# A change to a kernel

A Trainium2 kernel in raw Bass. Each change is traced through the code before it is run; then its result is given, and at the end why.

## The inputs

From the reference program:

~~~python
D_MODEL = 1024
BATCH = 1
SEQ = 256
DEPTH = 2
CHUNK = 64
MEM_LEN = 256
Q_BLOCK = 128
N_MIXERS = 2
DA_HEADS = 6
DA_HEAD_DIM = 64
DA_WIDTH = DA_HEADS * 2 * DA_HEAD_DIM
HG_HEADS = 6
HG_KEY_DIM = 128
HG_VAL_DIM = 128
HG_KEY_WIDTH = HG_HEADS * HG_KEY_DIM
HG_VAL_WIDTH = HG_HEADS * HG_VAL_DIM
MEM_HEADS = 4
MEM_HEAD_DIM = 64
MEM_WIDTH = MEM_HEADS * MEM_HEAD_DIM
MIX_WIDTH = DA_WIDTH + MEM_WIDTH
D_FF_DENSE = 2816
N_EXPERTS = 8
TOP_K = 2
D_FF_EXPERT = 3584
EPS = 1e-6
MASK_VALUE = -1e30
N_A = (DEPTH + 1) // 2
N_B = DEPTH // 2
F32 = jnp.float32
DEPTH_2 = 1
D_MIX = D_MODEL
GLA_HEADS = 4
GLA_DV = (D_MIX // 2) // GLA_HEADS
GLA_DK = GLA_DV // 2
GLA_GATE_RANK = 16
GLA_TAU = 16.0
GLA_CHUNK = 64
MOBA_HEADS = 8
MOBA_HD = (D_MIX - GLA_HEADS * GLA_DV) // MOBA_HEADS
MOBA_BLOCK = 256
MOBA_TOPK = 3
MOBA_QCHUNK = 8
REL_BUCKETS = 32
REL_MAX_DIST = 128
D_FF = 4 * D_MODEL
N_ADA = 6
GLA_QK_W = GLA_HEADS * GLA_DK
GLA_V_W = GLA_HEADS * GLA_DV
D_IN = sum(IN_WIDTHS)
def setup_inputs(seed=0):
    out = dict(first_inputs(seed))
    for name, value in second_inputs(seed + 1).items():
        if name != "x":
            out[name + "_2"] = value
    return out
def setup_inputs(seed=0):
    import zlib
    import numpy as np
    out = dict(_drawn_inputs(seed))
    spreads = {}
    factors = {'a_lam_k1': 3.059,
     'a_lam_q2': 3.217,
     'a_subln': 6.119,
     'a_mem_norm': 8.0,
     'b_norm_mix': 4.196,
     'b_out_norm': 8.0,
     'b_mem_norm': 8.0,
     'dense_norm': 4.298,
     'b_gla_gate_2': 3.188,
     'g_gla_out_2': 3.45,
     'moe_norm': 8.0}
    for name, (base, spread) in spreads.items():
        noise = np.random.default_rng([zlib.crc32(name.encode()), seed]).standard_normal(out[name].shape)
        drawn = base * np.exp(spread * noise) if base else spread * noise
        out[name] = __import__('jax').numpy.asarray(drawn.astype(out[name].dtype))
    for name, factor in factors.items():
        out[name] = (out[name] * factor).astype(out[name].dtype)
    return out
~~~

## The kernel

This version passes the check below. Parts that the changes do not touch are left out, as marked.

~~~python
from contextlib import ExitStack
import numpy as np
import concourse.bass as bass
from concourse import mybir
F32 = mybir.dt.float32
F32R = mybir.dt.float32r
BF16 = mybir.dt.bfloat16
I32 = mybir.dt.int32
U32 = mybir.dt.uint32
ALU = mybir.AluOpType
ACT = mybir.ActivationFunctionType
AX = mybir.AxisListType
P = 128
SEQ = 256
TILES = SEQ // P
D = 1024
# ... lines 17 to 58 left out
STAGES = ["prep", "memory", "a_in", "diff", "a_mem", "a_out", "dense", "b_in", "hgrn", "b_mem", "b_out",
          "route", "experts", "ada", "in_2", "gla", "moba", "out_2", "ff_2", "final"]
# ... lines 61 to 69 left out
        c[:, C_TREE + (level + 1) * P:C_TREE + (level + 2) * P] = (t == s + 1) & (s % 2 == 0)
    for tile in range(TILES):
        q, k = tile * P + a[:, None], np.arange(SEQ)[None, :]
        c[:, C_DIST + tile * SEQ:C_DIST + (tile + 1) * SEQ] = abs(q - k)
        c[:, C_MASK + tile * SEQ:C_MASK + (tile + 1) * SEQ] = np.where(k // CHUNK <= q // CHUNK, 0.0, MASKED)
    e = np.arange(EXPERTS)
    c[:, C_BEFORE:] = (e[None, :] < e[:, None]).astype(np.float32).reshape(1, -1)
    n = np.arange(2 * SEQ) - (SEQ - 1)
    exact = BUCKETS // 2
    ratio = np.maximum(n, 1).astype(np.float32) / exact
    large = exact + (np.log(ratio) / np.float32(np.log(MAX_DIST / exact)) * (BUCKETS - exact)).astype(np.int32)
    bucket = np.where(n < exact, n, np.minimum(large, BUCKETS - 1))
    b = np.zeros((BUCKETS + 1, 2 * SEQ), np.float32)
    b[:BUCKETS] = (np.arange(BUCKETS)[:, None] == bucket[None, :]) & (n >= 0)[None, :] & (n < SEQ)[None, :]
    b[BUCKETS] = np.where((n < 0) | (n >= SEQ), MASKED, 0.0)
    return c, b
class Signals:
    def __init__(self, who, semaphore, numbers):
        self.who, self.semaphore, self.numbers = who, semaphore, numbers
        self.name, self.sem, self.n = None, None, 0
    def stage(self, name):
        self.name = f"{self.who}_{name}"
        self.sem, self.n = self.semaphore(self.name), 0
    def __call__(self, *label):
        self.n += 1
        if label:
            assert label not in self.numbers, label
            self.numbers[label] = (self.name, self.n)
        return self.sem
    def also(self, *label):
        self.numbers[label] = (self.name, self.n)
    def last(self):
        return self.sem, self.n
def program(nc, A, consts, buckets, out, semaphores, numbers, known, stages, capacity):
    ctx = ExitStack()
    def sb(name, shape, dt=F32, stack=ctx):
        return stack.enter_context(nc.sbuf_tensor(name, shape, dt))
    def semaphore(name):
        if name not in semaphores:
            semaphores[name] = ctx.enter_context(nc.semaphore(name))
        return semaphores[name]
    def at(*label):
        if known is None:
            return semaphore("prep_dry"), 1
        name, n = known[label]
        return semaphore(name), n
    with ctx:
        raw = sb("raw", [P, RING, UNIT])
        w_hi = sb("w_hi", [P, SPLIT, UNIT], F32R)
        w_lo = sb("w_lo", [P, SPLIT, UNIT], F32R)
        x = sb("x", [P, TILES, D])
        gain = sb("gain", [P, 2, D])
        over = ExitStack()
        plain = sb("plain", [P, 2, KC * SEQ], F32, over)
        over.close()
        hT_hi = sb("hT_hi", [P, KC, SEQ], F32R)
        hT_lo = sb("hT_lo", [P, KC, SEQ], F32R)
        con = sb("con", [P, C_ALL])
        mix = sb("mix", [P, TILES, D])
        kv = sb("kv", [P, 2, TILES, 512])
        zero = sb("zero", [P, P], BF16)
# ... lines 131 to 136 stand in the diff
        headsq = sb("headsq", [P, TILES * HG_HEADS])
        neg_lam = sb("neg_lam", [P, 4])
        lb = sb("lb", [P, 4, HG_HEADS])
        b_gate = sb("b_gate", [P, 2])
        flag = sb("flag", [P, 2], I32)
        ident = con[:, C_IDENT:C_IDENT + P]
        over = ExitStack()
        proj = sb("proj", [P, TILES, 3584], F32, over)
        work = sb("work", [P, 9728], F32, over)
        over.close()
        hid_hi = sb("hid_hi", [P, 3, 2, SEQ], F32R, over)
        hid_lo = sb("hid_lo", [P, 3, 2, SEQ], F32R, over)
        hid = sb("hid", [P, 3, TILES, HID], F32, over)
        gated = sb("gated", [P, 2, TILES, HID], F32, over)
        over.close()
        e_hid_hi = sb("e_hid_hi", [P, EHID // P, P], F32R, over)
        e_hid_lo = sb("e_hid_lo", [P, EHID // P, P], F32R, over)
        e_hid = sb("e_hid", [P, EHID], F32, over)
        e_gated = sb("e_gated", [P, EHID], F32, over)
        slot_hi = sb("slot_hi", [P, 2, KC, P], F32R, over)
        slot_lo = sb("slot_lo", [P, 2, KC, P], F32R, over)
        rows = sb("rows", [P, 2, D], F32, over)
        y_rows = sb("y_rows", [P, 2, D], F32, over)
        taken = sb("taken", [P, 2, TILES, D], F32, over)
        w_router = sb("w_router", [P, KC, EXPERTS], F32, over)
        logits = sb("logits", [P, TILES, EXPERTS], F32, over)
        best = sb("best", [P, TILES, 8], F32, over)
        pairs_gt = sb("pairs_gt", [P, TILES, 64], F32, over)
        pairs_eq = sb("pairs_eq", [P, TILES, 64], F32, over)
        rank = sb("rank", [P, TILES, EXPERTS], F32, over)
        chosen = sb("chosen", [P, TILES, EXPERTS], F32, over)
        ranked = sb("ranked", [P, 2, TILES, EXPERTS], F32, over)
        seats = sb("seats", [P, TILES, EXPERTS], F32, over)
        row_f = sb("row_f", [P, 2, TILES], F32, over)
        y_row = sb("y_row", [P, 2 * TILES], U32, over)
        token_row = sb("token_row", [P, EXPERTS], U32, over)
        place = sb("place", [P, 2, TILES, EXPERTS], F32, over)
        ratio = sb("ratio", [P, 4, TILES], F32, over)
        counts = sb("counts", [P, 3 * EXPERTS + 1], F32, over)
        over.close()
        ada = sb("ada", [P, N_ADA, D], F32, over)
        proj2 = sb("proj2", [P, TILES, 3088], F32, over)
        work2 = sb("work2", [P, 4096], F32, over)
        w_gate = sb("w_gate", [GLA_RANK, 256], F32, over)
        over.close()
        ada_keep = sb("ada_keep", [P, N_ADA, D], F32, over)
        hid2_hi = sb("hid2_hi", [P, 3, 2, SEQ], F32R, over)
        hid2_lo = sb("hid2_lo", [P, 3, 2, SEQ], F32R, over)
        hid2 = sb("hid2", [P, 3, TILES, HID], F32, over)
        over.close()
        bank = [ctx.enter_context(nc.psum_tensor(f"bank{i}", [P, 512], F32)) for i in range(8)]
        ada_parts = nc.dram_tensor("ada_parts", (P, N_ADA * D), F32, kind="Internal").ap()
        h_dram = nc.dram_tensor("h_dram", (SEQ, D), F32, kind="Internal").ap()
        y_dram = nc.dram_tensor("y_dram", (EXPERTS * 2 * P, D), F32, kind="Internal").ap()
        rel_rows = nc.dram_tensor("rel_rows", (2 * MOBA_PAIRS, 2 * SEQ), F32, kind="Internal").ap()
        G = {}
        g = 0
        for name, units in (("kv_a", 2), ("kv_b", 2), ("a_in", 10), ("a_out", 4), ("dense", 3 * DENSE_STEPS),
                            ("b_in", 14), ("b_out", 4), ("experts", RING * EXPERT_STEPS * EXPERTS),
                            ("in_2", 13), ("out_2", 4), ("ff_2", 2 * FF2_STEPS)):
# ... lines 197 to 200 left out
        for name, blocks in (("kv_a", 1), ("kv_b", 1), ("a_in", 5), ("a_out", 2), ("b_in", 7), ("b_out", 2),
                             ("in_2", 7), ("out_2", 2)):
# ... lines 203 to 213 left out
        more_ring = Ring("more_", G["experts"], RING)
        block_out = semaphore("block_out")
# ... lines 216 to 235 left out
        W = {"kv_a": wide(A["a_w_mem_kv"]), "kv_b": wide(A["b_w_mem_kv"]), "a_in": wide(A["a_w_in"]),
             "a_out": wide(A["a_w_out"]), "b_in": wide(A["b_w_in"]), "b_out": wide(A["b_w_out"]),
             "in_2": wide(A["w_in_2"]), "out_2": wide(A["w_out_2"])}
# ... lines 239 to 246 left out
        COLS = {"kv_a": columns(512), "kv_b": columns(512), "a_in": columns(3 * DA_W + 256),
                "a_out": columns(D), "b_in": columns(4 * HG_W + 256), "b_out": columns(D),
                "in_2": [(0, 512), (512, 512), (1024, 512), (1552, 512), (2064, 512), (2576, 512)],
                "out_2": columns(D)}
# ... lines 251 to 296 left out
        class Decayed:
            def __init__(self, tag, groups, per, place, keys, v, widths):
# ... lines 299 to 305 left out
                self.dq = [z[:, 0:n // 2].rearrange("p (g s) -> p g s", g=groups)
                           for z in (mix[:, :, :].rearrange("p t d -> p (t d)"), plain[:, 1])]
# ... lines 308 to 362 left out
        dense_loop = Loop("dense")
# ... lines 364 to 366 left out
        def ada_sums(pool):
# ... lines 368 to 378 left out
            def row_block(k, last):
                for a in range(N_ADA):
# ... lines 381 to 389 left out
                    pool.tensor_tensor(acc[:, a, :], acc[:, a, :], row, ALU.add).then_inc(ada_ready, 1)
# ... lines 391 to 410 left out
        FIRST_STEP = G["experts"] + PROLOGUE
# ... lines 412 to 421 left out
        def _(sp):
            def load(R, g, rounds, src, split):
# ... lines 424 to 428 left out
                for n in range(2):
                    if split is two:
                        d, c = dst[:, :, n, :], src[:, :, n, :]
                    else:
                        k = dst.shape[1] // 2
                        d, c = dst[:, n * k:(n + 1) * k, :], src[:, n * k:(n + 1) * k, :]
# ... lines 435 to 445 left out
            sp.dma_start(mix[:, :, :], A["mem"][0].rearrange("(t p) d -> p t d", p=P)).then_inc(loaded["mem"], 16)
# ... lines 447 to 452 left out
            for name in ("a_in", "a_out"):
# ... lines 454 to 456 left out
            if have("dense"):
# ... lines 458 to 464 left out
                dense_step(G["dense"], 0, 0, 1)
                repeat(sp, DENSE_STEPS // 2, lambda i: dense_step(G["dense"] + 3, i, 2 * i + 1, 2))
            for name in ("b_in", "b_out"):
# ... lines 468 to 470 left out
            if have("experts"):
                def experts(R):
# ... lines 473 to 490 left out
                    expert_order(sp, lambda: up(G["experts"], 0, 0, 0), pair, R is more_ring)
                experts(ring)
                sp.wait_ge(*at("overflow"))
                more = sp.value_load(flag[0:1, 0:1], min_val=0, max_val=1)
                with sp.If(more > 0):
# ... lines 496 to 498 left out
                    experts(more_ring)
                    sp.wait_ge(more_ring.hi, RING + G["in_2"] - G["experts"])
                    sp.wait_ge(more_ring.lo, RING + G["in_2"] - G["experts"])
# ... lines 502 to 506 left out
            if have("out_2"):
                for j in range(2):
                    load_block("out_2", j)
            if have("ff_2"):
# ... lines 511 to 515 left out
                def ff_steps(i):
                    g0 = G["ff_2"]
# ... lines 518 to 524 left out
                ff_up(G["ff_2"] + 30, 0, 15)
                ff_down(G["ff_2"] + 31, 0, 15)
        @block.gpsimd
        def _(pool):
# ... lines 529 to 531 left out
            def load_gain():
                n = uses[0]
                name = GAINS[n]
                src = A[name]
                if len(src.shape) == 2:
                    src = src[0]
                if n >= 2:
                    pool.wait_ge(*at("gain used", n - 2))
                pool.dma_start(gain[:, n % 2, 0:src.shape[0]], src.partition_broadcast(P)).then_inc(gain_in[n % 2], 16)
# ... lines 541 to 543 left out
            pool.memset(ones[:, :], 1.0)
            pool.memset(zero[:, :], 0.0).then_inc(S("zero"), 1)
# ... lines 546 to 566 left out
            if have("experts"):
                pool.memset(y_zero, 0.0).then_inc(S("y zero"), 1)
# ... lines 569 to 572 left out
            if have("dense"):
# ... lines 574 to 581 left out
            if have("route"):
                pool.wait_ge(*at("b_out", "added", 1))
                pool.dma_start(w_router[:, :, :], A["moe_router"].rearrange("l (k p) e -> p (l k) e", p=P)).then_inc(loaded["router"], 16)
                load_gain()
                pool.wait_ge(*at("norm_moe", "h"))
                pool.dma_start(h_dram.rearrange("(t p) d -> p t d", p=P), mix[:, :, :]).then_inc(h_stored, 16)
            if have("ada"):
                load_gain()
            if have("experts"):
                L = expert_loop
                def gather(e):
                    pool.wait_ge(L.listed, 1 if e == 0 else 2)
                    if e >= 2:
                        pool.wait_ge(L.rows_turned, e - 1)
                    pool.indirect_dma_start(rows[:, e % 2, :], None, h_dram,
                                            bass.IndirectOffsetOnAxis(ap=token_row[:, e:e + 1], axis=0))\
                        .then_inc(L.rows_in[e % 2], 16)
                def store(e):
                    pool.wait_ge(L.y_out, e + 2)
                    pool.dma_start(y_place(e, 0), y_rows[:, e % 2, :]).then_inc(L.y_stored, 16)
                    pool.wait_ge(L.y_stored, 16 * (e + 1))
                    pool.sem_inc(L.y_free, 1)
                pool.wait_ge(h_stored, 16)
                pool.sem_inc(L.y_free, 2)
                for e in range(3):
                    gather(e)
                for e in range(EXPERTS):
                    if e + 3 < EXPERTS:
                        gather(e + 3)
                    store(e)
                pool.wait_ge(*at("route", "y_row"))
                pool.wait_ge(*at("experts run"))
                for t in range(TILES):
                    for c in range(2):
                        n = c * TILES + t
                        pool.indirect_dma_start(taken[:, c, t, :], None, y_dram,
                                                bass.IndirectOffsetOnAxis(ap=y_row[:, n:n + 1], axis=0)).then_inc(y_taken[t], 16)
            if have("ada"):
                pool.wait_ge(*at("experts done"))
                pool.wait_ge(ada_stored, 16)
                for n in range(N_ADA // 2):
                    pool.dma_start(ada[:, 2 * n:2 * n + 2, :].rearrange("p a d -> p (a d)"),
                                   ada_parts[:, 2 * n * D:(2 * n + 2) * D]).then_inc(ada_back[n], 16)
                pool.dma_start(w_gate[:, :], A["w_gla_gate_2"][0]).then_inc(loaded["wgate"], 16)
            if have("in_2"):
                load_gain()
            if have("gla"):
                load_gain()
                tree_keys(pool, S, "gla")
            if have("moba"):
                pool.wait_ge(rel_stored, 16)
                for i in range(MOBA_PAIRS):
                    if i >= 2:
                        pool.wait_ge(*at("moba", "biased", i - 2))
                    else:
                        pool.wait_ge(*at("gla", "products"))
                    for m in range(2):
                        src = bass.AP(rel_rows.tensor, (2 * i + m) * 2 * SEQ, [[1, P], [P, TILES], [1, SEQ]])
                        pool.dma_start(bias_place(i)[:, m], src).then_inc(loaded[f"bias{i % 2}"], 16)
            if have("ff_2"):
                load_gain()
            if have("final"):
                load_gain()
            for t in range(TILES):
                pool.wait_ge(*at("result", t))
# ... lines 647 to 652 stand in the diff
        @block.scalar
        def _(act):
            S = Signals("scalar", semaphore, numbers)
            S.stage("prep")
            def split_hi(R, g, rounds, n=UNIT):
                u = g - R.first
                act.wait_ge(R.landed[g % RING], 32 * (u // RING + 1) + 32 * rounds)
                before = u - SPLIT + 1 + R.credit
                if before > 0:
# ... lines 662 to 672 stand in the diff
                sq.then_inc(S(tag, "squares"), 1)
                act.wait_ge(*at(tag, "variance"))
                act.activation(rstd[:, :], sumsq[:, :], ACT.Sqrt).then_inc(S(tag, "deviation"), 1)
            def turn_split(tag, unit):
                act.wait_ge(ring.used, unit) if unit else None
                for n in range(4):
                    act.wait_ge(*at(tag, "turned", n))
                    act.activation(flat(hT_hi[:, 2 * n:2 * n + 2, :]), bank[6 + n % 2][:, :], ACT.Copy)\
                       .then_inc(S(tag, "hi", n), 1)
            def turn_copy(tag, dst, cols, scale=1.0):
                for n in range(0, cols, 512):
                    act.wait_ge(*at(tag, "turned", n // 512))
                    act.activation(dst[:, n:n + 512], bank[6 + n // 512 % 2][:, 0:min(512, cols - n)], ACT.Copy, scale=scale)\
                       .then_inc(S(tag, "taken", n // 512), 1)
            def begin(name):
                for h in range(2):
                    split_hi(ring, G[name] + h, 0, 4 * COLS[name][0][1])
            def product(name, dst, meanwhile=None):
                def leave(j):
                    c, n = COLS[name][j]
                    act.wait_ge(ring.used, G[name] + 2 * j + 2)
                    for t in range(TILES):
                        out_ = act.activation(dst[:, t, c:c + n], bank[2 * ((B[name] + j) % 3) + t][:, 0:n], ACT.Copy)
                    out_.then_inc(block_out, 1)
                for j, (c, n) in enumerate(COLS[name]):
                    for h in range(2 if j or name == "kv_a" else 0):
                        split_hi(ring, G[name] + 2 * j + h, 0, 4 * n)
                    if j > 0 and dst is not None:
                        leave(j - 1)
                if meanwhile is not None:
                    meanwhile()
                if dst is not None:
                    leave(len(COLS[name]) - 1)
            def pairs(a, before=None):
                turn_copy(a.tag + "_q", flat(a.qT), a.n * SEQ)
                turn_copy(a.tag + "_k", flat(a.kT), a.n * SEQ)
                if before is not None:
                    head_norm(before)
                def exponentials(i):
                    k = i % 2
                    act.wait_ge(*at(a.tag, "max", i))
                    for m in range(2):
                        for t in range(TILES):
                            j = 2 * m + t
                            e = act.activation(a.probs[k][:, m, t, :], a.probs[k][:, m, t, :], ACT.Exp,
                                               bias=top[:, k, j:j + 1], accum_out=sums[:, i % 4, j:j + 1])
                    e.then_inc(S(a.tag, "exp", i), 1)
                exponentials(0)
                for i in range(a.n):
                    k = i % 2
                    if i + 1 < a.n:
                        exponentials(i + 1)
                    act.wait_ge(*at(a.tag, "turned", i))
                    if i >= 2:
                        act.wait_ge(*at(a.tag, "values", i - 2))
                    for m in range(2):
                        c = act.activation(flat(a.probsT[k][:, m]), bank[4 + m][:, :], ACT.Copy)
                    c.then_inc(S(a.tag, "probsT", i), 1)
            def head_norm(tag):
                act.wait_ge(*at(tag, "head variance"))
                act.activation(headsq[:, :], headsq[:, :], ACT.Sqrt).then_inc(S(tag, "head deviation"), 1)
            def decayed_out(d):
                act.wait_ge(*at(d.tag, "level", LEVELS + 1))
                done = 0
                for b, heads in enumerate(cross_banks(d)):
                    n = len(heads)
                    c = act.activation(flat(d.cross[:, done:done + n, :]), bank[b][:, 0:n * P], ACT.Copy)
                    done += n
                c.then_inc(S(d.tag, "cross"), 1)
                act.wait_ge(*at(d.tag, "products"))
                for n, (t, h0, m) in enumerate(out_pieces(d)):
                    c = act.activation(mix[:, t, h0 * P:(h0 + m) * P], bank[n][:, 0:m * P], ACT.Copy)
# ... lines 745 to 782 left out
            if have("memory"):
                S.stage("memory")
                norm("norm_kv_a", mix, proj, (loaded["mem"], 16))
                turn_split("norm_kv_a", 0)
                product("kv_a", kv[:, 0], lambda: (norm("norm_a", x, mix, (loaded["x"], 16), at("norm_kv_b", "h")), begin("kv_b")))
                turn_split("norm_kv_b", G["kv_b"])
                product("kv_b", kv[:, 1], lambda: begin("a_in"))
            if have("a_in"):
                S.stage("a_in")
                prepare()
                turn_split("norm_a", G["a_in"])
# ... lines 794 to 801 left out
            if have("a_out"):
                S.stage("a_out")
                act.wait_ge(loaded["c"], 16)
                act.activation(c_col[:, :], c_col[:, :], ACT.Silu).then_inc(S("ada", "c"), 1)
                begin("a_out")
                turn_split("mix_a", G["a_out"])
                product("a_out", None)
            if have("dense"):
                S.stage("dense")
                for h in range(2):
                    split_hi(ring, G["dense"] + h, 0)
                norm("norm_dense", x, mix, at("a_out", "added", 1))
                turn_split("norm_dense", G["dense"])
                mlp_round(ring, dense_loop, G["dense"], 0, 0, TILES, 1)
                repeat(act, DENSE_STEPS // 2,
                       lambda i: mlp_round(ring, dense_loop, G["dense"] + 3, i, 2 * i + 1, TILES, 2))
            if have("b_in"):
                S.stage("b_in")
                begin("b_in")
                norm("norm_b", x, mix, [at("dense", "added", t) for t in range(TILES)])
                turn_split("norm_b", G["b_in"])
# ... lines 823 to 839 left out
            if have("b_out"):
                S.stage("b_out")
                begin("b_out")
                turn_split("mix_b", G["b_out"])
                product("b_out", None)
            if have("route"):
                S.stage("route")
                norm("norm_moe", x, mix, at("b_out", "added", 1))
                turn_split("norm_moe", G["experts"])
                act.wait_ge(*at("route", "gap"))
                act.activation(ratio[:, 1, :], ratio[:, 0, :], ACT.Exp).then_inc(S("route", "exp"), 1)
            if have("experts"):
                S.stage("experts")
                def experts(R, L, again):
# ... lines 854 to 878 left out
                    def first():
                        g = G["experts"]
# ... lines 881 to 913 left out
                experts(ring, expert_loop, 0)
                act.wait_ge(*at("overflow"))
                more = act.value_load(flag[0:1, 0:1], min_val=0, max_val=1)
                with act.If(more > 0):
# ... lines 918 to 920 left out
                    experts(more_ring, more_loop, 1)
                    act.wait_ge(more_ring.used, RING + G["in_2"] - G["experts"])
            if have("ada"):
                S.stage("ada")
                norm("norm_final", x, mix, at("experts done"))
                ada_out(0, 6)
            if have("in_2"):
                norm("norm_2", x, mix, at("norm_final", "h"))
# ... lines 929 to 931 left out
                turn_split("norm_2", G["in_2"])
# ... lines 933 to 947 left out
                for grp in range(2):
                    c = act.activation(f[:, grp, :], bank[7][:, grp * SEQ:(grp + 1) * SEQ], ACT.Sigmoid, bias=b_gate[:, grp:grp + 1])
                c.then_inc(S(), 1)
                act.wait_ge(*S.last())
                act.activation(flat(f), flat(f), ACT.Ln).then_inc(S(), 1)
                act.wait_ge(*S.last())
                act.activation(flat(f), flat(f), ACT.Exp, scale=1.0 / GLA_TAU).then_inc(S("gla", "f"), 1)
                gr_cols = proj2[:, :, 1024:1536]
                act.activation(gr_cols, gr_cols, ACT.Silu).then_inc(S("gla", "silu"), 1)
                decayed_out(gla)
            if have("moba"):
                S.stage("moba")
                pairs(moba, "gla")
            if have("out_2"):
                S.stage("out_2")
                begin("out_2")
                turn_split("mix_2", G["out_2"])
                product("out_2", None)
            if have("ff_2"):
                S.stage("ff_2")
                norm("norm_ff", x, mix, at("out_2", "added", 1))
                turn_split("norm_ff", G["ff_2"])
                def hidden_hi(p, step):
                    act.wait_ge(ff_loop.turned, step + 1)
                    act.activation(flat(hid2_hi[:, p]).rearrange("p (k t s) -> p t k s", k=2, t=TILES),
                                   bank[p][:, :].rearrange("p (t k s) -> p t k s", k=2, t=TILES), ACT.Copy)\
                       .then_inc(ff_loop.hid_hi, 1)
                def ff_round(i):
                    g = G["ff_2"]
                    split_hi(ring, g, i)
                    split_hi(ring, g + 1, i)
                    split_hi(ring, g + 2, i)
                    split_hi(ring, g + 3, i)
                    hidden_hi(0, 3 * i)
                    split_hi(ring, g + 4, i)
                    hidden_hi(1, 3 * i + 1)
                    split_hi(ring, g + 5, i)
                    hidden_hi(2, 3 * i + 2)
                repeat(act, FF2_STEPS // 3, ff_round)
                split_hi(ring, G["ff_2"] + 30, 0)
                split_hi(ring, G["ff_2"] + 31, 0)
                hidden_hi(0, 15)
            if have("final"):
                S.stage("final")
                norm("norm_out", x, mix, [at("ff_2", "added", t) for t in range(TILES)])
        @block.vector
        def _(dve):
            S = Signals("vector", semaphore, numbers)
            S.stage("prep")
            def f32(ap):
                return ap.bitcast(F32)
            def split_lo(R, g, rounds, n=UNIT):
                u = g - R.first
                dve.wait_ge(R.hi, u + 1 + R.credit + RING * rounds)
                before = u - SPLIT + 1 + R.credit
                if before > 0:
                    dve.wait_ge(R.used, before + RING * rounds)
                dve.tensor_tensor(w_lo[:, g % SPLIT, 0:n], raw[:, g % RING, 0:n], f32(w_hi[:, g % SPLIT, 0:n]),
                                  ALU.subtract).then_inc(R.lo, 1)
            def gain_row(n, width=D):
# ... lines 1008 to 1013 stand in the diff
                if ada_at is not None:
                    scale = ada[:, ada_at + 1, :]
                    dve.scalar_tensor_tensor(out=scale, in0=scale, scalar=1.0, in1=g, op0=ALU.add, op1=ALU.mult)\
                       .then_inc(S("gain used", n), 1)
                    g = scale
                dve.wait_ge(*at(tag, "deviation"))
                dve.reciprocal(rstd[:, :], rstd[:, :]).then_inc(S(), 1)
                dve.wait_ge(*S.last())
                for t in range(TILES):
                    h = dve.scalar_tensor_tensor(out=dst[:, t, 0:D], in0=src[:, t, :], scalar=rstd[:, t:t + 1], in1=g,
                                                 op0=ALU.mult, op1=ALU.mult)
                    if t < TILES - 1 and tag == "norm_out":
                        h.then_inc(S("result", t), 1)
                if ada_at is None:
                    h.then_inc(S(tag, "h"), 1)
                    S.also("gain used", n)
                    return
                h.then_inc(S(), 1)
                dve.wait_ge(*S.last())
                for t in range(TILES):
                    h = dve.tensor_tensor(dst[:, t, 0:D], dst[:, t, 0:D], ada[:, ada_at, :], ALU.add)
                h.then_inc(S(tag, "h"), 1)
            def turn_split(tag):
                for n in range(4):
                    dve.wait_ge(*at(tag, "hi", n))
                    dve.tensor_tensor(flat(hT_lo[:, 2 * n:2 * n + 2, :]), bank[6 + n % 2][:, :],
                                      f32(flat(hT_hi[:, 2 * n:2 * n + 2, :])), ALU.subtract).then_inc(S(tag, "taken", n), 1)
            def product(name, added, gate=None):
                def add(j):
                    c, n = COLS[name][j]
                    dve.wait_ge(ring.used, G[name] + 2 * j + 2)
                    for t in range(TILES):
                        y = bank[2 * ((B[name] + j) % 3) + t][:, 0:n]
                        if gate is not None:
                            dve.tensor_tensor(mix[:, t, c:c + n], y, gate[:, c:c + n], ALU.mult).then_inc(S(), 1)
                            dve.wait_ge(*S.last())
                            y = mix[:, t, c:c + n]
                        o = dve.tensor_tensor(x[:, t, c:c + n], x[:, t, c:c + n], y, ALU.add)
                    o.then_inc(block_out, 1)
                    numbers[(name, "added", j)] = ("block_out", B[name] + j + 1)
                for j, (c, n) in enumerate(COLS[name]):
                    for h in range(2):
                        split_lo(ring, G[name] + 2 * j + h, 0, 4 * n)
                    if added and j > 0:
                        add(j - 1)
                if added:
                    add(len(COLS[name]) - 1)
            def pairs(a, bias=None, scale=PAIR_SCALE):
                def scores(i):
                    k = i % 2
                    if bias == "distance":
                        slope = 2.0 ** (-8.0 * (i + 1) / DA_HEADS)
                        dve.scalar_tensor_tensor(out=flat(diff_bias), in0=con[:, C_DIST:C_DIST + 2 * SEQ], scalar=-slope,
                                                 in1=con[:, C_MASK:C_MASK + 2 * SEQ], op0=ALU.mult, op1=ALU.add).then_inc(S(), 1)
                        dve.wait_ge(*S.last())
                    if bias == "rows":
                        dve.wait_ge(loaded[f"bias{k}"], 32 * (i // 2 + 1))
                    if i >= 2:
                        dve.wait_ge(*at(a.tag, "turned", i - 2))
                    dve.wait_ge(*at(a.tag, "scores", i))
                    for m in range(2):
# ... lines 1075 to 1077 left out
                        elif bias == "distance":
                            o = dve.scalar_tensor_tensor(out=s_out, in0=s_in, scalar=scale, in1=flat(diff_bias),
                                                         op0=ALU.mult, op1=ALU.add)
                        else:
                            o = dve.scalar_tensor_tensor(out=a.probs[k][:, m], in0=s_in.rearrange("p (t s) -> p t s", t=TILES),
                                                         scalar=scale, in1=bias_place(i)[:, m, :, ::-1],
                                                         op0=ALU.mult, op1=ALU.add)
# ... lines 1085 to 1089 left out
                def outputs(i):
# ... lines 1091 to 1100 left out
                    if a.tag == "diff":
# ... lines 1102 to 1104 left out
                        dve.tensor_tensor(mix[:, :, i * P:(i + 1) * P], diff_sum[:, 0:2, :], diff_sum[:, 2:4, :],
                                          ALU.add).then_inc(S(a.tag, "out", i), 1)
                    else:
                        c = a.first + i * P
                        dve.tensor_tensor(mix[:, :, c:c + P].rearrange("p t (m d) -> p m t d", m=2),
# ... lines 1110 to 1118 left out
            def head_norm(tag, heads, scratch, n, ready, factor=1.0, gate=None):
                w = heads * P
                m = mix[:, :, 0:w]
# ... lines 1122 to 1126 left out
                dve.tensor_reduce(sq, scratch.rearrange("p t (h d) -> p (t h) d", h=heads), AX.X, ALU.add).then_inc(S(), 1)
# ... lines 1128 to 1130 left out
                dve.tensor_scalar(sq, sq, 1.0 / P, EPS, ALU.mult, ALU.add).then_inc(S(tag, "head variance"), 1)
# ... lines 1132 to 1222 left out
            def add_mlp(label, units, gate=None):
                dve.wait_ge(ring.used, units)
                for t in range(TILES):
                    for n in range(2):
                        c = slice(n * 512, (n + 1) * 512)
                        y = bank[4 + 2 * t + n][:, :]
                        if gate is not None:
                            dve.tensor_tensor(mix[:, t, c], y, gate[:, c], ALU.mult).then_inc(S(), 1)
                            dve.wait_ge(*S.last())
                            y = mix[:, t, c]
                        o = dve.tensor_tensor(x[:, t, c], x[:, t, c], y, ALU.add)
                    o.then_inc(S(label, "added", t), 1)
            if have("memory"):
                S.stage("memory")
                norm("norm_kv_a", mix, proj, 0)
                g = gain_row(1)
                for t in range(TILES):
                    h = dve.scalar_tensor_tensor(out=proj[:, t, D:2 * D], in0=mix[:, t, :], scalar=rstd[:, t:t + 1], in1=g,
# ... lines 1241 to 1243 left out
                turn_split("norm_kv_a")
                product("kv_a", False)
                norm("norm_a", x, mix, 2)
                turn_split("norm_kv_b")
                product("kv_b", False)
            if have("a_in"):
# ... lines 1250 to 1254 left out
                dve.tensor_reduce(neg_lam[:, 0:2], lam4[:, 0:2, :], AX.X, ALU.add).then_inc(S("lam sums"), 1)
# ... lines 1256 to 1260 left out
                dve.tensor_scalar(neg_lam[:, 2:3], neg_lam[:, 2:3], -LAM_INIT, None, ALU.add).then_inc(S(), 1)
# ... lines 1262 to 1268 left out
                dve.tensor_scalar(lb[:, 3, :], lb[:, 2, :], -1.0, 1.0, ALU.mult, ALU.add).then_inc(S(), 1)
                turn_split("norm_a")
                product("a_in", False)
            if have("diff"):
# ... lines 1273 to 1275 left out
                if have("experts"):
# ... lines 1277 to 1281 left out
            if have("a_out"):
                S.also("mix_a")
                S.stage("a_out")
                turn_split("mix_a")
                product("a_out", True)
            if have("dense"):
                S.stage("dense")
                norm("norm_dense", x, mix, 4)
                turn_split("norm_dense")
                mlp_round(ring, dense_loop, G["dense"], 0, 0, TILES, 1)
                repeat(dve, DENSE_STEPS // 2,
                       lambda i: mlp_round(ring, dense_loop, G["dense"] + 3, i, 2 * i + 1, TILES, 2))
                add_mlp("dense", G["b_in"])
            if have("b_in"):
                S.stage("b_in")
                norm("norm_b", x, mix, 5)
                turn_split("norm_b")
                product("b_in", False)
            if have("hgrn"):
# ... lines 1301 to 1309 left out
                dve.tensor_tensor(hgrn.after, hgrn.after, low, ALU.add).then_inc(S(), 1)
# ... lines 1311 to 1317 left out
            if have("b_out"):
                S.also("mix_b")
                S.stage("b_out")
                turn_split("mix_b")
                product("b_out", True)
            if have("route"):
                S.stage("route")
                norm("norm_moe", x, mix, 7)
                turn_split("norm_moe")
# ... lines 1327 to 1343 left out
                dve.tensor_tensor(pairs_eq[:, :, :], pairs_eq[:, :, :], pairs_gt[:, :, :], ALU.add).then_inc(S(), 1)
                dve.wait_ge(*S.last())
                dve.tensor_reduce(flat(rank[:, :, :]), pairs_eq[:, :, :].rearrange("p t (e f) -> p (t e) f", e=EXPERTS),
                                  AX.X, ALU.add).then_inc(S(), 1)
# ... lines 1348 to 1353 left out
                dve.tensor_tensor(place[:, 0], order, seats[:, :, :], ALU.add)
                dve.tensor_copy(counts[:, 0:3 * EXPERTS], bank[1][:, 0:3 * EXPERTS]).then_inc(S(), 1)
                dve.wait_ge(*S.last())
                if capacity < P:
# ... lines 1358 to 1360 left out
                    dve.tensor_tensor(flat(place[:, 0]), flat(place[:, 0]), pairs_gt[:, 0, 0:2 * EXPERTS], ALU.add)\
                       .then_inc(S(), 1)
                    dve.wait_ge(*S.last())
            def route_rest():
# ... lines 1365 to 1368 left out
                dve.tensor_scalar(place[:, 1], order, -float(capacity), None, ALU.add)
                number = con[:, C_IOTA:C_IOTA + EXPERTS].unsqueeze(1).broadcast_to([P, TILES, EXPERTS])
                dve.scalar_tensor_tensor(out=pairs_eq[:, :, 0:EXPERTS], in0=number, scalar=2.0 * P, in1=order,
                                         op0=ALU.mult, op1=ALU.add)
                dve.tensor_reduce(most, counts[:, 2 * EXPERTS:3 * EXPERTS], AX.X, ALU.max).then_inc(S(), 1)
                dve.wait_ge(*S.last())
                dve.tensor_tensor(place[:, 1], place[:, 1], seats[:, :, :], ALU.add)
                dve.tensor_scalar(flag[:, 0:1], most, capacity + 0.5, None, ALU.is_gt)\
                   .then_inc(S("overflow"), 1)
                if capacity < P:
# ... lines 1379 to 1381 left out
                    dve.tensor_tensor(pairs_eq[:, :, 0:EXPERTS], pairs_eq[:, :, 0:EXPERTS], pairs_eq[:, :, 16:16 + EXPERTS],
                                      ALU.add).then_inc(S(), 1)
# ... lines 1384 to 1388 left out
                dve.tensor_reduce(flat(row_f[:, :, :]), ranked[:, :, :, :].rearrange("p c t e -> p (c t) e"), AX.X, ALU.add)\
# ... lines 1390 to 1393 left out
                dve.tensor_scalar(ratio[:, 2, :], ratio[:, 1, :], 1.0, None, ALU.add).then_inc(S(), 1)
# ... lines 1395 to 1398 left out
            if have("experts"):
                S.stage("experts")
                def experts(R, L, again):
# ... lines 1402 to 1419 left out
                    def first():
                        g = G["experts"]
# ... lines 1422 to 1469 left out
                experts(ring, expert_loop, 0)
                more = dve.value_load(flag[0:1, 0:1], min_val=0, max_val=1)
                with dve.If(more > 0):
                    dve.sem_inc(more_ring.lo, RING)
                    experts(more_ring, more_loop, 1)
                    dve.wait_ge(more_loop.y_free, EXPERTS + 2)
                dve.memset(headsq[:, :], 1.0).then_inc(S("experts run"), 1)
                dve.wait_ge(*at("route", "shares"))
                for c in range(2):
                    for t in range(TILES):
                        if c == 0:
                            dve.wait_ge(y_taken[t], 32)
                        o = dve.scalar_tensor_tensor(out=x[:, t, :], in0=taken[:, c, t, :], scalar=ratio[:, 2 + c, t:t + 1],
                                                     in1=x[:, t, :], op0=ALU.mult, op1=ALU.add)
# ... lines 1484 to 1487 left out
                dve.memset(headsq[:, :], 1.0).then_inc(S("experts done"), 1)
            if have("ada"):
                S.stage("ada")
                norm("norm_final", x, x, 8)
                dve.wait_ge(*at("ada", "out", 3))
            if have("in_2"):
                S.stage("in_2")
                norm("norm_2", x, mix, 9, 0)
                dve.wait_ge(*at("ada", "out", 11))
                turn_split("norm_2")
# ... lines 1498 to 1509 left out
            if have("out_2"):
                S.also("mix_2")
                S.stage("out_2")
                turn_split("mix_2")
                product("out_2", True, ada[:, 2, :])
            if have("ff_2"):
                S.stage("ff_2")
                norm("norm_ff", x, mix, 11, 3)
                turn_split("norm_ff")
# ... lines 1519 to 1529 left out
                def ff_round(i):
                    g = G["ff_2"]
# ... lines 1532 to 1544 left out
                g = G["ff_2"] + 30
# ... lines 1546 to 1549 left out
                add_mlp("ff_2", g + 2, ada[:, 5, :])
            if have("final"):
                S.stage("final")
                norm("norm_out", x, x, 12)
# ... lines 1554 to 1558 left out
        def _(pe):
# ... lines 1560 to 1590 left out
            def turn_split(tag, src, ready):
                turn(tag, [src[:, t, k * P:(k + 1) * P] for k, t in NORM_BLOCKS], ready)
# ... lines 1593 to 1685 left out
            def seed(banks):
                for b in banks:
                    pe.matmul(bank[b][:, :], zero[:, :], con[:, 0:SEQ].bitcast(BF16), start=True, stop=False,
# ... lines 1689 to 1725 left out
            if have("memory"):
                S.stage("memory")
                pe.wait_ge(loaded["ident"], 16)
                turn_split("norm_kv_a", proj, at("norm_kv_a", "h"))
                product("kv_a", "norm_kv_a")
                turn_split("norm_kv_b", proj[:, :, D:2 * D], at("norm_kv_b", "h"))
                product("kv_b", "norm_kv_b")
            if have("a_in"):
# ... lines 1734 to 1739 left out
                turn_split("norm_a", mix, at("norm_a", "h"))
                pe.wait_ge(*at("rel rows"))
                product("a_in", "norm_a")
# ... lines 1743 to 1748 left out
            if have("a_out"):
                S.stage("a_out")
                turn_split("mix_a", mix, at("mix_a"))
                product("a_out", "mix_a")
            if have("dense"):
                S.stage("dense")
                turn_split("norm_dense", mix, at("norm_dense", "h"))
                pe.wait_ge(*at("zero"))
                mlp_round(ring, dense_loop, G["dense"], 0, 0, TILES, 1, model_xs, "norm_dense")
                repeat(pe, DENSE_STEPS // 2,
                       lambda i: mlp_round(ring, dense_loop, G["dense"] + 3, i, 2 * i + 1, TILES, 2, model_xs))
            if have("b_in"):
                S.stage("b_in")
                turn_split("norm_b", mix, at("norm_b", "h"))
                product("b_in", "norm_b")
# ... lines 1764 to 1776 left out
            if have("b_out"):
                S.stage("b_out")
                turn_split("mix_b", mix, at("mix_b"))
                product("b_out", "mix_b")
            if have("route"):
                S.stage("route")
                turn_split("norm_moe", mix, at("norm_moe", "h"))
                turned("norm_moe")
# ... lines 1785 to 1793 left out
                pe.wait_ge(*at("zero"))
                later = con[:, C_LATER:C_LATER + P]
                for c, terms in enumerate((((later, 0),), ((ones[:, :], 0), (later, 1)), ((ones[:, :], 0), (ones[:, :], 1)))):
# ... lines 1797 to 1800 left out
            if have("experts"):
                S.stage("experts")
                def experts(R, L, again):
# ... lines 1804 to 1842 left out
                    def first():
                        g = G["experts"]
# ... lines 1845 to 1887 left out
                experts(ring, expert_loop, 0)
                pe.wait_ge(*at("overflow"))
                more = pe.value_load(flag[0:1, 0:1], min_val=0, max_val=1)
                with pe.If(more > 0):
# ... lines 1892 to 1894 left out
                    experts(more_ring, more_loop, 1)
            if have("ada"):
                S.stage("ada")
                pe.wait_ge(*at("experts done"))
                for j in range(2 * N_ADA):
# ... lines 1900 to 1902 left out
                    pe.matmul(bank[j % 6][:, :], ones[:, :], ada[:, j // 2, j % 2 * 512:(j % 2 + 1) * 512], start=True, stop=True)\
                      .then_inc(S("ada", "summed", j), 1)
            if have("in_2"):
                S.stage("in_2")
                turn_split("norm_2", mix, at("norm_2", "h"))
                pe.wait_ge(*at("ada", "out", 11))
                product("in_2", "norm_2")
# ... lines 1910 to 1935 left out
            if have("out_2"):
                S.stage("out_2")
                turn_split("mix_2", mix, at("mix_2"))
                product("out_2", "mix_2")
            if have("ff_2"):
                S.stage("ff_2")
                turn_split("norm_ff", mix, at("norm_ff", "h"))
                turned("norm_ff")
# ... lines 1944 to 1961 left out
                def ff_round(i):
                    g = G["ff_2"]
# ... lines 1964 to 1973 left out
                up(0, G["ff_2"] + 30, 0)
                turn_hidden(0, 15)
                down(0, 15, G["ff_2"] + 31, 0)
# ... lines 1977 to 1981 left out
def build(nc, shapes, known=None, stages=STAGES, capacity=CAPACITY):
    A = {n: nc.dram_tensor(f"in_{n}", s, F32, kind="ExternalInput").ap() for n, s in shapes.items()}
# ... lines 1984 to 2000 left out
~~~

## The check

Each version is built for the chip and then run in the instruction-level simulator with its race detector on. The run must end, and the outputs must be finite and agree with the reference within bounds. A version can fail by a data race, a semaphore race, a deadlock, NaN or inf, wrong values, a read of memory that it has not written, or a refusal by the build. The simulator fills memory that was never written with NaN and refuses most reads of bytes that still belong to an earlier tile. The race detector takes semaphore waits and drains, with what follows from them, as order. Queue order serves between TensorE's matmuls and transposes, except in the row-tile case below; on another engine it does not order a compute instruction's write after an earlier compute instruction's read, whatever the distance. It also counts as data races, when nothing orders them, two engines on one PSUM bank and 32-partition quadrant, reads included; two matmuls from different row tiles of one tiling mode into one bank and quadrant; and two Pool instructions in which different Q7 cores both read or both write the same 16 partitions, the cores being counted from each operand's start partition. A wait on an engine's compute instruction covers its earlier compute instructions. Most reads of SBUF or PSUM bytes last written under another tensor's name are refused, padding included.

## Change 1, to the kernel above

~~~diff
--- before.py
+++ after.py
@@ -131,6 +131,7 @@
         ones = sb("ones", [P, P])
         c_col = sb("c_col", [P, KC])
         sumsq = sb("sumsq", [P, TILES])
+        early = sb("early", [P, 16])
         rstd = sb("rstd", [P, TILES])
         top = sb("top", [P, 2, 4])
         sums = sb("sums", [P, 4, 4])
@@ -647,6 +648,12 @@
                 pool.dma_start(out[0, t * P:(t + 1) * P, :], x[:, t, :]).then_inc(out_stored, 16)
             pool.wait_ge(rel_stored, 16)
             pool.wait_ge(out_stored, 16 * TILES)
+        def ready_for(at):
+            return {"norm_dense": at("a_out", "added", 1), "norm_b": at("dense", "added", 1), "norm_moe": at("b_out", "added", 1),
+                    "norm_final": at("experts done"), "norm_2": at("norm_final", "h"), "norm_ff": at("out_2", "added", 1),
+                    "norm_out": at("ff_2", "added", 1)}
+        def halves(tag):
+            return tag not in ("norm_kv_a", "norm_a")
         def flat(ap):
             return ap.rearrange("p a b -> p (a b)")
         NORM_BLOCKS = [(kc, t) for kc in range(KC) for t in range(TILES)]
@@ -662,11 +669,18 @@
                     act.wait_ge(R.hi_used, before + RING * rounds)
                     act.wait_ge(R.lo, before + RING * rounds)
                 act.activation(w_hi[:, g % SPLIT, 0:n], raw[:, g % RING, 0:n], ACT.Copy).then_inc(R.hi, 1)
+            loads = [0]
+            def load_sqrt():
+                if loads[0] == 0:
+                    act.wait_ge(*at("zero"))
+                act.activation(early[:, loads[0]:loads[0] + 1], ones[:, 0:1], ACT.Sqrt)
+                loads[0] += 1
             def norm(tag, src, junk, *waits):
                 *waits, tiles = waits
+                load_sqrt()
                 for w in waits:
                     act.wait_ge(*w)
-                for t in range(TILES):
+                for t in range(1 if halves(tag) else TILES):
                     if t == 0 or isinstance(tiles, list):
                         act.wait_ge(*(tiles[t] if isinstance(tiles, list) else tiles))
                     sq = act.activation(junk[:, t, 0:D], src[:, t, :], ACT.Square, accum_out=sumsq[:, t:t + 1])
@@ -1008,6 +1022,11 @@
                 dve.wait_ge(gain_in[n % 2], 16 * (n // 2 + 1))
                 return gain[:, n % 2, 0:width]
             def norm(tag, src, dst, n, ada_at=None):
+                if halves(tag):
+                    dve.wait_ge(*ready_for(at)[tag])
+                    dve.tensor_tensor_reduce(mix[:, 1, :], src[:, 1, :], src[:, 1, :], 1.0, 0.0, ALU.mult, ALU.add, sumsq[:, 1:2])\
+                       .then_inc(S(), 1)
+                    dve.wait_ge(*S.last())
                 dve.wait_ge(*at(tag, "squares"))
                 dve.tensor_scalar(sumsq[:, :], sumsq[:, :], 1.0 / D, EPS, ALU.mult, ALU.add).then_inc(S(tag, "variance"), 1)
                 g = gain_row(n)
~~~

### Trace

1. The diff, hunk by hunk.
 - Hunk 1 adds SBUF tensor `early` [P, 16] fp32, 64 bytes per partition.
 - Hunk 2 adds the helpers `ready_for(at)`, a table from norm tag to a wait, and `halves(tag)`, false only for `norm_kv_a` and `norm_a`.
 - Hunk 3 adds ScalarE `load_sqrt`, which reads `ones[:, 0:1]` and writes one column of `early`. It also cuts the ScalarE squares loop to t = 0 for halves tags.
 - Hunk 4 adds a VectorE wait, a `tensor_tensor_reduce` from `src[:, 1, :]` into `mix[:, 1, :]` and `sumsq[:, 1:2]`, and a wait on it.

2. `early` and its columns. The ScalarE norms are kv_a, a, dense, b, moe, final, 2, ff and out, so `loads[0]` runs 0 to 8. The last slice is `early[:, 8:9]`, inside 16. Nothing printed reads `early`, and no column is written twice. The full space total cannot be formed, because RING, UNIT, SPLIT and C_ALL are not printed; growth is 64 bytes.

3. Is `ones` written before its first ScalarE read? Pool issues `pool.memset(ones[:, :], 1.0)`, then `pool.memset(zero[:, :], 0.0).then_inc(S("zero"), 1)`. The first `load_sqrt` waits `at("zero")`, and a wait on an engine's compute instruction covers that engine's earlier compute instructions. Later calls follow on ScalarE after that wait. No printed line rewrites `ones`.

4. Could that wait close a cycle? ScalarE now needs Pool's zero memset before `norm_kv_a`. Pool would block earlier only in a `load_gain` with n >= 2, on "gain used" 0, which needs ScalarE's deviation. Lines 541 to 543 are left out. They must hold the advance of `uses[0]`, and what else they hold cannot be seen. Three gains ahead of the memset would be needed for a hang; nothing printed shows that.

5. Operands of the new VectorE instruction. Both inputs are the same SBUF slice `x[:, 1, :]`, 128 partitions by 1024 fp32, so they start in one quadrant. The main output has the same shape and the accumulator output is [P, 1]. Mult then add with scale 1.0 and seed 0.0 gives the sum of squares, the value ScalarE used to give by `accum_out`. No printed line shows another use of this builder, so its positional order rests on the diff; the Trainium skill does not say.

6. The label table. `ready_for` evaluates seven labels at every call.
 - `numbers[(name, "added", j)]` supplies a_out, b_out and out_2 at j = 1.
 - `S(label, "added", t)` supplies dense and ff_2 at t = 1.
 - `S("experts done")` and `S(tag, "h")` for norm_final supply the others.
 In the dry pass `at` returns `prep_dry` without lookup; in the real pass all labels exist with the full STAGES. The keys match the seven halves tags.

7. Can VectorE wait on itself for ever? For norm_dense it waits for `block_out` at B + 2, raised by its own `add(1)` issued before. The dense and ff_2 `added` 1 increments come from `add_mlp`, issued before the norm. "experts done" is the memset before `norm_final`. "norm_final h" is raised in the preceding norm. All are already issued. On `block_out`, the b_in leaves need norm_b first, so no other increment can fill the a_out wait.

8. First trip, norm_dense. Could `mix[:, 1]` still be read by the PE turn of mix_a? `add(1)` waits `ring.used` for the product that consumed those transposes, and MATMULs complete in program order. VectorE then waits on added 1, which covers its x writes. Both x and mix are ordered.

9. ScalarE's half. It writes `mix[:, 0]` and `sumsq[:, 0:1]`; VectorE writes `mix[:, 1]` and `sumsq[:, 1:2]`. These are disjoint bytes. VectorE then waits its own S() and `squares` before `tensor_scalar` on both columns. The self-wait is needed, since the skill's VectorE page says the DRAIN does not make a same-engine read-after-write safe, and it is present.

10. Reuse of `sumsq`. ScalarE's Sqrt reads both columns and raises deviation. VectorE waits deviation before the reciprocal in that norm, so its next-norm write of column 1 follows that read. ScalarE's next write of column 0 waits for a VectorE event that follows the same deviation wait. No hole appears.

11. Middle trip, norm_b. The list form now waits only `tiles[0]`, dense added 0. The removed wait is added 1; it guarded only the read of `x[:, 1]`. That read has moved to VectorE, which waits added 1 itself. ScalarE may square tile 0 while VectorE adds tile 1, on disjoint x, and `add_mlp` for dense has no gate and leaves mix alone.

12. norm_moe and norm_final. Pool's `h_dram` store reads all of mix after "norm_moe h". The next new mix write is norm_final's. Is the DMA finished? Pool waits `h_stored` 16 before gathering, and later raises `y_taken[t]`; VectorE waits `y_taken[t]` before "experts done". That chain closes the write after read. norm_final has src and dst both x. ScalarE reads `x[:, 0]` before `squares`, VectorE reads `x[:, 1]` before S(), and the in-place write follows both.

13. norm_2. VectorE waits "norm_final h" and rewrites `mix[:, 1]`, whose earlier junk write was waited on. ScalarE writes only tile 0, and the final dst writes follow deviation.

14. Last trips, norm_ff and norm_out. The gated adds write and read mix on VectorE. For norm_ff, added 1 covers all of them. For norm_out, ScalarE may start on `mix[:, 0]` after added 0, while VectorE is still writing `mix[:, 1, c]` for the gate. Tile 0's gated value was read by the add before added 0, so the bytes do not meet. VectorE's own junk write follows added 1.

15. Numbering. The new unlabelled S() shifts later VectorE counts, but all labels come from the dry run, and the norm calls lie outside the repeated rounds. Both passes count alike.

16. Weighing. No race, stale read or wrong sum follows from the printed lines. The riskiest access is the norm_final write of `mix[:, 1, :]` against Pool's store, closed by `pool.wait_ge(h_stored, 16)` through `y_taken`. Left over are the positional arguments of `tensor_tensor_reduce` and the hidden Pool lines before the zero memset. The forecast is a pass.

Verdict before the run: it passes the check (chance of passing: 83 in 100).

### Result

The version passed the check. It also gave the right result on a Trainium2 chip.

## Why change 1 passed

A near version failed with a data race:

~~~text
RaceCondition: Single-core race (core 0)
READ(x) without proper synchronization with prior op WRITE(x) which is DVE instruction #128, but this READ is only synchronized with DVE instructions through #126.
Prior Instruction I-7858 : DVE TensorTensor out=[dt.float32@x_set+1024:[[2048, 128], [1, 512]]] in=[dt.float32@x_set+1024:[[2048, 128], [1, 512]], dt.float32@bank3_set:[[512, 128], [1, 512]]] op=AluOpType.add  update:S[block_out]++1
[cut]
~~~

From that version to this one:

~~~diff
--- before.py
+++ after.py
@@ -649,4 +649,8 @@
             pool.wait_ge(rel_stored, 16)
             pool.wait_ge(out_stored, 16 * TILES)
+        def ready_for(at):
+            return {"norm_dense": at("a_out", "added", 1), "norm_b": at("dense", "added", 1), "norm_moe": at("b_out", "added", 1),
+                    "norm_final": at("experts done"), "norm_2": at("norm_final", "h"), "norm_ff": at("out_2", "added", 1),
+                    "norm_out": at("ff_2", "added", 1)}
         def halves(tag):
             return tag not in ("norm_kv_a", "norm_a")
@@ -1020,5 +1024,5 @@
             def norm(tag, src, dst, n, ada_at=None):
                 if halves(tag):
-                    dve.wait_ge(*S.last())
+                    dve.wait_ge(*ready_for(at)[tag])
                     dve.tensor_tensor_reduce(mix[:, 1, :], src[:, 1, :], src[:, 1, :], 1.0, 0.0, ALU.mult, ALU.add, sumsq[:, 1:2])\
                        .then_inc(S(), 1)
~~~

The change moves the square of tile 1 onto VectorE, the engine that has just written `x[:, 1, :]`. For `norm_dense` those writes are the last `product("a_out", True)` adds, and they increment `block_out`, not `S`.

The near version had `dve.wait_ge(*S.last())`. `S.stage("dense")` had just executed `self.sem, self.n = self.semaphore(self.name), 0`, so that wait asked for value 0 and ordered nothing. The message shows a read of `x` against DVE #128, the add into `x_set+1024` from `bank3_set` with `update:S[block_out]++1`, with order only through #126. The message does not print the reader. It is likely the `tensor_tensor_reduce` of `norm_dense`, since offset 1024 is tile 1, columns 0 to 511.

`dve.wait_ge(*ready_for(at)[tag])` closes it. For `norm_dense` it waits on `at("a_out", "added", 1)`, which is `block_out` at B + 2. That increment follows the `add(0)` increment of #128, and a wait on a compute instruction covers that engine's earlier compute instructions.

The deciding rule is the check's: the race detector takes semaphore waits and drains as order, and queue order on VectorE does not stand in for them. The skill's VectorE page agrees that the DRAIN does not make a same-engine read after write safe. On the other side, `dve.wait_ge(*S.last())` followed by the wait on `squares` orders both `sumsq` columns before `tensor_scalar`.

The trace in hindsight. The forecast was right. Step 8 decided it with "VectorE then waits on added 1, which covers its x writes", supported by step 7's B + 2. Step 11 says the same for `norm_b`. For `norm_final`, `norm_2`, `norm_ff` and `norm_out`, steps 7, 13 and 14 name the event waited for without spelling out the `x` read, and `norm_moe` gets no such line. Step 16 ranked the `mix[:, 1, :]` write against Pool's store as riskiest, while the near version broke at the `x` read.

Steps 2, 4 and 5 left doubts: the space total, the Pool lines left out before the zero memset, and the positional arguments of `tensor_tensor_reduce`. The pass settles all three for this build and these inputs, and the correct chip result agrees with it.

To carry over. When work moves onto the engine that produced its input, check that a wait, a drain or what follows from them orders it after the producer; here `S.last()` right after `S.stage` waits for 0 and orders nothing.
